# A change to a kernel

A Trainium2 kernel in raw Bass for eight cores. Each change is traced through the code before it is run; then its result is given, and at the end why.

## The inputs

From the reference program:

~~~python
D_MODEL = 1024
BATCH = 8
SEQ = 2048
DEPTH = 2
MEM_LEN = 256
POOL_GROUPS = 4
POOL_GROUP_DIM = D_MODEL // 16
POOL_WIDTH = POOL_GROUPS * POOL_GROUP_DIM
POOL_WINDOWS = (2, 4, 8, 16)
FOX_HEADS = 8
FOX_HEAD_DIM = 64
FOX_WIDTH = FOX_HEADS * FOX_HEAD_DIM
Q_BLOCK = 128
SGU_GROUPS = 4
SGU_GROUP_DIM = D_MODEL // 16
SGU_WIDTH = SGU_GROUPS * SGU_GROUP_DIM
SGU_CHUNK = 128
N_BRANCH = 3
OFF_A = 0
OFF_Q = OFF_A + POOL_WIDTH
OFF_K = OFF_Q + FOX_WIDTH
OFF_V = OFF_K + FOX_WIDTH
OFF_F = OFF_V + FOX_WIDTH
OFF_C = OFF_F + FOX_HEADS
OFF_G = OFF_C + 2 * SGU_WIDTH
N_IN = OFF_G + N_BRANCH * D_MODEL
XATTN_HEADS = 4
XATTN_HEAD_DIM = D_MODEL // XATTN_HEADS
D_FF = 4 * D_MODEL
EPS = 1e-6
NEG = -1e30
kernel_name = "hybrid_pool_fox_sgu_gated_block"
def setup_inputs(seed: int = 0) -> dict:
    key = jax.random.key(seed)
    ks = jax.random.split(key, 24)
    L, D = DEPTH, D_MODEL
    nrm = lambda k, shape, fan_in: jax.random.normal(k, shape, jnp.float32) * (fan_in ** -0.5)
    gain = lambda k, shape: 1.0 + 0.05 * jax.random.normal(k, shape, jnp.float32)
    b_forget = jnp.linspace(1.0, 6.0, FOX_HEADS, dtype=jnp.float32)[None, :] + 0.1 * jax.random.normal(ks[3], (L, FOX_HEADS), jnp.float32)
    return {
        "x": jax.random.normal(ks[0], (BATCH, SEQ, D), jnp.float32),
        "mem": jax.random.normal(ks[1], (BATCH, MEM_LEN, D), jnp.float32),
        "norm_mix_g": gain(ks[2], (L, D)),
        "w_in": nrm(ks[4], (L, D, N_IN), D),
        "b_forget": b_forget,
        "pool_w": nrm(ks[5], (L, POOL_GROUPS, POOL_GROUP_DIM, POOL_GROUP_DIM), POOL_GROUP_DIM),
        "pool_scale": gain(ks[6], (L, POOL_WIDTH)),
        "sgu_norm_g": gain(ks[7], (L, SGU_WIDTH)),
        "sgu_w": nrm(ks[8], (L, SGU_GROUPS, SGU_CHUNK, SGU_CHUNK), SGU_CHUNK),
        "sgu_b": gain(ks[9], (L, SGU_GROUPS, SGU_CHUNK)),
        "w_branch_a": nrm(ks[10], (L, POOL_WIDTH, D), POOL_WIDTH),
        "w_branch_b": nrm(ks[11], (L, FOX_WIDTH, D), FOX_WIDTH),
        "w_branch_c": nrm(ks[12], (L, SGU_WIDTH, D), SGU_WIDTH),
        "b_gate": 0.01 * jax.random.normal(ks[13], (L, N_BRANCH * D), jnp.float32),
        "w_out": nrm(ks[14], (L, D, D), D),
        "norm_xattn_g": gain(ks[15], (L, D)),
        "norm_mem_g": gain(ks[16], (L, D)),
        "w_xq": nrm(ks[17], (L, D, D), D),
        "w_xkv": nrm(ks[18], (L, D, 2 * D), D),
        "w_xo": nrm(ks[19], (L, D, D), D),
        "norm_ffn_g": gain(ks[20], (L, D)),
        "w_ff1": nrm(ks[21], (L, D, D_FF), D),
        "w_ff2": nrm(ks[22], (L, D_FF, D), D_FF),
        "final_norm_g": gain(ks[23], (D,)),
    }
~~~

## The kernel

This version passes the check below. Parts that the changes do not touch are left out, as marked.

~~~python
import numpy as np
from contextlib import ExitStack
import concourse.bass as bass
import concourse.mybir as mybir
from concourse.bass_utils import run_bass_kernel_spmd
F32 = mybir.dt.float32
BF16 = mybir.dt.bfloat16
AF = mybir.ActivationFunctionType
ALU = mybir.AluOpType
D = 1024
S = 2048
DEPTH = 2
MEM = 256
TT = 512
NTT = S // TT
OFF_A, OFF_Q, OFF_K, OFF_V, OFF_F, OFF_C, OFF_G = 0, 256, 768, 1280, 1792, 1800, 2312
N_IN = 5384
EPS = 1e-6
VPL = 61
NV = VPL * DEPTH + 8
C_ID, C_U, C_INV, C_NEG, C_BEFORE, NCST = 0, 128, 256, 288, 416, 544
NWS = 7
PAGE = 256
NHC = 4
COLUMNS = {"proj": 2048, "f": 640, "p1": 2048, "gv": 2048, "gu": 2048, "kv": 2048, "fold": 512, "mix": 600, "turn": 560, "nmm": 512, "wo": 4096,
           "mg": 1024, "mh": 1024, "xs": 8192, "xd": 2048, "xo": 4096, "ff1": 4096}
class Sig:
    def __init__(self, name):
        self.name, self.sem, self.n, self.at = name, None, 0, {}
    def up(self, event, by=1):
        self.n += by
        self.at[event] = self.n
        return by
class Eng:
    def __init__(self, h, dry):
        self.h, self.dry, self.past = h, dry, {}
    def wait_ge(self, sig, event):
        if self.dry:
            return
        v = sig.at[event]
        if self.past.get(sig.name, 0) < v:
            self.past[sig.name] = v
            self.h.wait_ge(sig.sem, v)
class Dry:
    def nothing(self, *a, **k):
        return self
# ... lines 47 to 49 left out
    def __init__(self, items, free=None):
        self.items, self.turn, self.got = list(items), 0, {}
        self.free = {} if free is None else free
    def take(self, user, sig, event):
        i = self.items[self.turn % len(self.items)]
        self.turn += 1
        self.got[user] = (i, self.free.get(i))
        self.free[i] = (sig, event)
class Sigs:
    def __init__(self):
        self.every = []
        def s(name):
            self.every.append(Sig(name))
            return self.every[-1]
# ... lines 64 to 70 left out
        self.square, self.mean, self.rstd = s("square"), s("mean"), s("rstd")
        self.kcopy, self.fexp, self.flog = s("kcopy"), s("fexp"), s("flog")
        self.prob, self.acopy, self.fold = s("prob"), s("acopy"), s("fold")
        self.half, self.tanh, self.gvcopy, self.vrs = s("half"), s("tanh"), s("gvcopy"), s("vrs")
# ... lines 75 to 80 left out
        self.rden, self.tail, self.ao = s("rden"), s("tail"), s("ao")
        self.pair2, self.pooled, self.wbds = s("pair2"), s("pooled"), s("wbds")
        self.cube, self.inner, self.gelu, self.gsq = s("cube"), s("inner"), s("gelu"), s("gsq")
        self.wcm, self.vscaled, self.mixb, self.mixed = s("wcm"), s("vscaled"), s("mixb"), s("mixed")
        self.gated, self.added, self.merged = s("gated"), s("added"), s("merged")
        self.x, self.xpn, self.hid = s("x"), s("xpn"), s("hid")
        self.ginit, self.gsum, self.gpool = s("ginit"), s("gsum"), s("gpool")
        self.xin = [[s("xin0_%d" % dc) for dc in range(8)]]
        for t in range(1, NTT):
            halves = [s("xin%d_%d" % (t, i)) for i in range(4)]
            self.xin.append([halves[dc // 2] for dc in range(8)])
        self.w = [s("w%d" % i) for i in range(NWS)]
        self.staged = [s("staged%d" % i) for i in range(6)]
        self.drounded, self.grounded = s("drounded"), s("grounded")
        self.xadded = s("xadded")
        self.w2nd = [s("w2nd%d" % i) for i in range(NWS)]
        self.wc = [s("wc%d" % i) for i in range(6)]
        self.vecs, self.cst, self.wf, self.wbd, self.wsg, self.sgb = s("vecs"), s("cst"), s("wf"), s("wbd"), s("wsg"), s("sgb")
        self.rows = [s("rows%d" % hc) for hc in range(NHC)]
        self.mem = s("mem")
        self.xsave = [s("xsave%d" % t) for t in range(NTT)]
        self.out = s("out")
def build(n_layers=DEPTH):
    nc = bass.Bass("TRN2", target_bir_lowering=False)
    def din(name, shape):
        return nc.dram_tensor(name, list(shape), F32, kind="ExternalInput").ap()
    xT = din("xT", [8, 128, S])
    memT = din("memT", [8, 128, MEM])
    w_in = din("w_in", [DEPTH, D, N_IN])
    w_qkv = din("w_qkv", [DEPTH, 3, 4, 128, 1024])
    w_f = din("w_f", [DEPTH, 128, 256])
    pool_wbd = din("pool_wbd", [DEPTH, 128, 2, 128])
    sgu_wT = din("sgu_wT", [DEPTH, 128, 4, 128])
    sgub = din("sgub", [DEPTH, 2, 128, 128])
    w_ba = din("w_branch_a", [DEPTH, 256, D])
    w_bb = din("w_branch_b", [DEPTH, 512, D])
    w_bc = din("w_branch_c", [DEPTH, 256, D])
# ... lines 118 to 125 left out
    outT = nc.dram_tensor("outT", [8, 128, S], F32, kind="ExternalOutput").ap()
    xs_t = nc.dram_tensor("xsave", [8, 128, S], F32).ap()
    total = nc.sbuf_top - nc.sbuf_base - 128
    outer = ExitStack()
    outer.enter_context(nc.sbuf_tensor("slab", [128, total], mybir.dt.uint8))
    base0 = nc.sbuf_base - total
    ps = outer.enter_context(nc.psum_tensor("ps", [128, 8, 512], F32))
    names = {}
    top = [(base0 + PAGE - 1) // PAGE * PAGE]
    def at(name, shape, dt, place):
        names[name] = names.get(name, -1) + 1
        return nc.alloc_sbuf_tensor_at("%s%d" % (name, names[name]), list(shape), dt, offset=place)
    def size(shape, dt):
        n = int(np.prod(shape[1:])) * (4 if dt == F32 else 2)
        return (n + PAGE - 1) // PAGE * PAGE
    def new(name, shape, dt):
        place = top[0]
        top[0] += size(shape, dt)
        assert top[0] <= base0 + total, (name, top[0] - base0 - total)
        return at(name, shape, dt, place)
    class Area:
        def __init__(self, start, n):
            self.at, self.end = start, start + n
        def put(self, name, shape, dt):
            place = self.at
            self.at += size(shape, dt)
            assert self.at <= self.end, (name, self.at - self.end)
            return at(name, shape, dt, place)
    XR = top[0]
    top[0] += 65536
    A = new("A", [128, 8, S], BF16)
    MR = top[0]
    top[0] += 32768
    CR = top[0]
    top[0] += 32768
    WS = top[0]
# ... lines 162 to 165 left out
    TB = top[0]
# ... lines 167 to 181 left out
    before = new("before", [128, 128], BF16)
# ... lines 183 to 193 left out
    MT = xa.at
# ... lines 195 to 217 left out
    wcm = mr.put("wcm", [128, 4, 128], BF16)
# ... lines 219 to 230 left out
    P3 = at("P3", [128, 3, 512], BF16, CR + 12288)
    G = at("G", [128, 8, D], BF16, CR)
    H = at("H", [128, 8, D], BF16, CR + 16384)
# ... lines 234 to 236 left out
    def col(i):
        return vecs[:, i:i + 1]
    def cols(t):
        return slice(t * TT, (t + 1) * TT)
    def at3(a, c):
        return a.rearrange("p (a c) -> p a c", c=c)
# ... lines 243 to 246 left out
        def __init__(self, items, oldest=False):
            self.last = 0
            self.items, self.turn, self.oldest = [i if isinstance(i, tuple) else (i,) for i in items], 0, oldest
    every8, low4, low7, fb, xob = Banks(range(8)), Banks(range(4)), Banks(range(7)), Banks((6, 7), True), Banks((6, 7))
# ... lines 251 to 253 left out
    def take(ring, user, sig, event):
        if ring.oldest:
            item = min([i for i in ring.items if i[0] not in held], key=lambda i: ended.get(i[0], -1))
            assert ended.get(item[0], -1) < len(plan) + 1
        else:
            while any(b in held for b in ring.items[ring.turn % len(ring.items)]):
                ring.turn += 1
            item = ring.items[ring.turn % len(ring.items)]
            ring.turn += 1
        ended[item[0]] = 1e9 if ring.oldest else 0
        ring.last = item[0]
        bank[user] = (item[0], [bank_free[b] for b in item if b in bank_free])
        for b in item:
            bank_free[b] = (sig, event)
# ... lines 268 to 274 left out
    def begin_loads():
        while wanted and slots:
            name = wanted.pop(0)
            w_at[name] = slots.pop(0)
            plan.append(("load", name))
            if name[0] == "qkv" and name[3] == 2:
                for which in range(3):
                    plan.append(("load2", name[:3] + (which,)))
    def want(name, pieces, done, after=()):
        w_src[name] = (pieces, after)
        ending[done[0]] = (name, done[1], done[2])
        wanted.append(name)
    def step(*what):
        if what[0] == "free":
            held.discard(what[1])
            return
        plan.append(what)
        if what in ending:
            name, sig, event = ending[what]
            slots.append((w_at[name][0], (sig, event)))
            begin_loads()
    def steps(*whats):
        for what in whats:
            step(*what)
    def cols256(src, q):
        return [(slice(0, 8), slice(0, 256), src[:, q * 256:q * 256 + 256])]
    def norm(n, src, gcol, dst, ready, ring, tw=TT, pair=(), dst_free=()):
        norm_of[n] = (src, gcol, dst, ready, tw, pair, dst_free, 8 if not pair else 2 if n in QUADS else 4)
        ring_of[n] = ring
        Rsr.take(n, s.normed, (n, 7))
    def nsq(n, lo=0, hi=8):
        pair = norm_of[n][5]
        for i in range(lo, hi):
            if pair:
                if norm_of[n][7] == 2 and i % 2 == 0:
                    Tr.take(("nsq", n, i), s.dsum, (n, "quad", i // 4))
                else:
                    Tr.take(("nsq", n, i), s.gsum if pair[i // 2] == "pool" else s.dsum, (n, i // 2))
                step("nsq", n, i)
            else:
                Sqr.take((n, i), s.pnorm, (n, i))
                step("nsq", n, i)
    def nadd(n, lo, hi):
        for j in range(lo, hi):
            if norm_of[n][7] == 4:
                Sqr.take((n, j), s.pnorm, (n, j))
            step("nadd", n, j)
    def nsum(n, j):
        Sqr.take((n, j), s.pnorm, (n, j))
        step("nsum", n, j)
    def nmm(n, lo=0, hi=None):
        if lo == 0 and n in ring_of:
            take(ring_of[n], ("norm", n), s.rstd, n)
            held.add(bank["norm", n][0])
        for j in range(lo, norm_of[n][7] if hi is None else hi):
            step("nmm", n, j)
    def nend(n):
        step("nrs", n)
        held.discard(bank["norm", n][0])
        ended[bank["norm", n][0]] = len(plan)
        for dc in range(8):
            step("nout", n, dc)
    def sides(n):
        q, o, w = (0.8, 1, 3) if n[:2] == ("mix", 0) else (1.6, 2, 6)
        if norm_of[n][7] == 2:
            units = [(2.4, lambda: nsq(n, 0, 2)), (2.4, lambda: (nadd(n, 0, 1), nsq(n, 2, 4))), (2.4, lambda: nadd(n, 1, 2)),
                     (2.4, lambda: (nsum(n, 0), nsq(n, 4, 6))), (2.4, lambda: (nadd(n, 2, 3), nsq(n, 6, 8))), (2.4, lambda: nadd(n, 3, 4)),
                     (3, lambda: nsum(n, 1)), (8, lambda: nmm(n, 0, 2))]
        elif norm_of[n][5]:
            units = [(3.4, lambda: nsq(n, 0, 2))] + [(3.4, lambda i=i: (nadd(n, i - 1, i), nsq(n, 2 * i, 2 * i + 2))) for i in (1, 2, 3)]
            units += [(3.4, lambda: nadd(n, 3, 4)), (4, lambda: nmm(n, 0, 4))]
        else:
            units = [(q, lambda: nsq(n, 0, 2)), (q, lambda: nsq(n, 2, 4))]
            units += [(q, lambda i=i: (nmm(n, i, i + 1), nsq(n, i + 4, i + 5) if i < 4 else None)) for i in range(8)]
        def mean():
            step("nrs", n)
            held.discard(bank["norm", n][0])
            ended[bank["norm", n][0]] = len(plan)
        return units + [(0, mean)] + [(o if dc else w, lambda dc=dc: step("nout", n, dc)) for dc in range(8)]
# ... lines 354 to 367 left out
    def weight(groups):
        return sum(f[0] for f in groups)
    QUADS = [("xat", 0, 0), ("xat", 0, 1), ("xat", 1, 0), ("xat", 1, 1), ("mix", 1, 0), ("mix", 1, 1), ("mix", 1, 2), ("fin", 0, 0), ("fin", 1, 0)]
    PAIR = ("pool", "dve", "pool", "dve")
    def work(a):
        n = 0
        for st in plan[a:]:
            if st[0] == "score":
                n += 2 * (512 - max(0, st[4] - 4 * st[3]) * 128)
            elif st[0] == "value":
                n += 2 * 72 * (4 - max(0, st[4] - 4 * st[3]))
            elif st[0] == "ff2":
                n += 8 * st[6]
            else:
                n += COLUMNS.get(st[0], 0)
        return n / 1000
    def mix_norm(l, t, ring):
        n = ("mix", l, t)
        if l == 0:
            ready, free = [(s.xin[t][dc], "first") for dc in range(8)], []
        else:
            ready = [(s.x, ("ff2", l - 1, 3, dc, t, 0)) for dc in range(8)]
            free = [(s.ff1, (l - 1, 3, 3, 1, t))]
        norm(n, lambda dc: xt[t][:, dc, :], l * VPL, lambda dc: A[:, dc, cols(t)], ready, ring,
             pair=PAIR if l and t < 3 else (), dst_free=free)
        return n
    def x_norm(what, l, t, ring, pair):
        n = (what, l, t)
        if what == "xat":
            ready, gcol, free = [(s.x, ("wo", l, dc, t)) for dc in range(8)], l * VPL + 36, (s.gate, (l, 7, t, 2))
        else:
            ready, gcol, free = [(s.x, ("xo", l, dc, t)) for dc in range(8)], l * VPL + 52, (s.xscore, (l, t, 3))
        norm(n, lambda dc: xt[t][:, dc, :], gcol, lambda dc: A[:, dc, cols(t)], ready, ring, pair=pair, dst_free=[free])
        return n
    def qkv(l, hc, t, ring, parts="qkv"):
        def one(what):
            e = (l, hc, t)
            take(ring, (what,) + e, {"q": s.qdone, "k": s.kcopy if hc == 0 else s.kdone, "v": s.vdone}[what], e)
            return [[("proj", what, l, hc, t, 0)], [("proj", what, l, hc, t, 1)]], []
        return [(2, lambda what=what: one(what)) for what in parts]
    def forget(l):
        def one():
            take(fb, ("f", l), s.scan, (l, "off"))
            return [[("f", l, 0)], [("f", l, 1), ("flog", l)]], [[], [], [("before", l), ("fparts", l), ("rows", l, 0)]]
        return [(2, one)]
    def pooling(l):
        def one(fc, t):
            take(fb, ("p1", l, fc, t), s.acopy, (l, fc, t))
            return [[("p1", l, fc, t, 0)], [("p1", l, fc, t, 1)]], [[], [("psum", l, fc, t)], [], [], [], [("pdiff", l, fc, t)]]
        return [(2, lambda fc=fc, t=t: one(fc, t)) for fc in range(2) for t in range(NTT)]
    def gelu(e):
        take(fb, e, s.half, e)
        Tr.take(("t1",) + e, s.gelu, e)
        Tr.take(("t2",) + e, s.gelu, e)
    def gate_v(l):
        def one(cp):
            e = ("gv", l, cp)
            gelu(e)
            return [[e + (0,)], [e + (1,), ("half",) + e]], [[("cube",) + e], [], [("tanh",) + e], [("gelu",) + e], [("gvsq", l, cp)]]
        return [(2, lambda cp=cp: one(cp)) for cp in range(8)]
    def gate_u(l):
        def one(fc, t):
            e = ("gu", l, fc, t)
            gelu(e)
            return [[e + (0,)], [e + (1,), ("half",) + e]], [[("cube",) + e], [], [("tanh",) + e], [("gelu",) + e]]
        return [(2, lambda fc=fc, t=t: one(fc, t)) for fc in range(2) for t in range(NTT)]
    def mixes(l):
        def one(fc, t):
            e = ("mix", l, fc, t)
            take(fb, e, s.mixb, e)
            Tr.take(e, s.mixed, e[1:])
            return [[e]], []
        return [(1, lambda fc=fc, t=t: one(fc, t)) for fc in range(2) for t in range(NTT)]
    def kvs(l):
        def one(i):
            take(fb, ("kv", l, i), s.kvcopy, (l, i))
            return [[("kv", l, i, 0)], [("kv", l, i, 1)]], []
        return [(2, lambda i=i: one(i)) for i in range(8)]
    def mem_norm(l, flow):
        n = ("mem", l, 0)
        norm_of[n] = (lambda dc: mT[:, dc, :], l * VPL + 44, lambda dc: hm[:, dc, :], [(s.mem, l)] * 8, MEM, PAIR, [], 4)
        def sums():
            take(fb, ("norm", n), s.rstd, n)
            Rsr.take(n, s.normed, (n, 7))
            nmm(n, 0, 4)
            step("nrs", n)
            ended[fb.last] = len(plan)
        def begin():
            at = flow.beat + 2
            for i in range(4):
                flow.behind.setdefault(at + i, []).append(lambda i=i: (nsq(n, 2 * i, 2 * i + 2), nadd(n, i, i + 1)))
            flow.behind.setdefault(at + 7, []).append(sums)
            for dc in range(8):
                flow.behind.setdefault(at + 13 + dc, []).append(("nout", n, dc))
        return [(0, [begin])]
    def one_step(*what):
        return [(0, [what])]
    def both(a, c):
        out, k = [], 0
        for i, f in enumerate(a):
            while k < len(c) and k * len(a) < i * len(c):
                out.append(c[k])
                k += 1
            out.append(f)
        return out + c[k:]
    class Flow:
        def __init__(self):
            self.beat, self.behind, self.jobs, self.pieces, self.pooled = 0, {}, [], [], 0
            self.given, self.bank = set(), 0
        def add(self, jobs):
            self.jobs += jobs
        def left(self):
            return len(self.pieces) + sum(n for n, _ in self.jobs)
# ... lines 481 to 501 left out
        def next(self):
            self.beat += 1
            self.do(self.behind.pop(self.beat, ()))
        def do(self, whats):
            for what in whats:
                if isinstance(what, tuple):
                    step(*what)
                else:
                    what()
        def finish(self):
            while self.pieces or self.jobs:
                self.piece()
                self.next()
            while self.behind:
                self.next()
    def attention(l, flow, jobs):
        done = 0
        blocks = [(hc, Qi, kj) for hc in range(NHC) for Qi in range(NTT) for kj in range(4 * Qi + 4)]
        per = len(blocks) // NHC
        def cost(b):
            nq = 4 - max(0, b[2] - 4 * b[1])
            return nq * 0.4
# ... lines 524 to 554 left out
                    def turn(e=(l, hc, Qi)):
                        take(fb, ("turn",) + e, s.ao, e)
                        step("turn", *e)
                        ended[fb.last] = len(plan)
# ... lines 559 to 602 left out
    def mixer(l):
        flow = Flow()
        def run_with(jobs, units):
            flow.add(jobs)
            count = flow.left()
            def one():
                flow.piece()
                flow.next()
            weave([(2.05, one)] * count, units, 2)
        if l == 0:
            n = mix_norm(0, 0, fb)
            for i in range(8):
                nsq(n, i, i + 1)
                nmm(n, i, i + 1)
            nend(n)
            run_with(qkv(l, 0, 0, low4), sides(mix_norm(0, 1, fb)))
            step("init", l, 1)
            step("gvw", l)
            step("poolw", l)
            run_with(qkv(l, 1, 0, low4, "qk") + qkv(l, 0, 1, low4) + qkv(l, 1, 0, low4, "v"), sides(mix_norm(0, 2, fb)))
            step("consts")
            run_with(qkv(l, 1, 1, low4) + qkv(l, 0, 2, low4), sides(mix_norm(0, 3, fb)))
        else:
            run_with(qkv(l, 0, 0, low4) + qkv(l, 1, 0, low4, "qk") + qkv(l, 0, 1, low4), sides(mix_norm(l, 3, fb)))
            step("init", l, 1)
            step("gvw", l)
            step("poolw", l)
            run_with(forget(l) + qkv(l, 1, 0, low4, "v") + qkv(l, 1, 1, low4) + qkv(l, 0, 2, low4), [])
        step("mload", l)
        run_with((forget(l) if l == 0 else []) + qkv(l, 1, 2, low4) + qkv(l, 0, 3, low4) + mem_norm(l, flow), [])
        def allqkv(hc, t0=0, t1=NTT):
            return [f for t in range(t0, t1) for f in qkv(l, hc, t, fb)]
        def rows(hc):
            return one_step("rows", l, hc)
        more = one_step("wf", l + 1) if l + 1 < n_layers else []
        pool_ = pooling(l)
        jobs = [rows(1) + allqkv(1, 3) + one_step("wcm", l) + one_step("init", l, 2)
                + one_step("wbds", l) + both(allqkv(2), pool_[:3] + gate_v(l) + kvs(l)[:4]) + rows(2) + more
                + one_step("vrs", l), [],
                pool_[3:5] + both(allqkv(3), pool_[5:]) + rows(3), both(kvs(l)[4:], gate_u(l) + mixes(l))]
        attention(l, flow, jobs)
        step("xback", l)
        for j in range(8):
            for t in range(NTT):
                for br in range(3):
                    e = (l, j, t, br)
                    take(every8, ("gate",) + e, s.sig, e)
                    Txr.take(("gate",) + e, s.added if br == 1 else s.merged, (l, j, t))
                    step("gate", *e)
                if j == t == 0:
                    take(every8, ("turn", l, 3, 3), s.ao, (l, 3, 3))
                    step("turn", l, 3, 3)
                if j % 2 == t == 0:
                    take(every8, ("fold", l, j // 2), s.fold, (l, j // 2))
                    step("fold", l, j // 2)
# ... lines 658 to 662 left out
    def cross(l):
        def wo(t, ring, lo=0, hi=8):
            for j in range(lo, hi):
                take(ring, ("wo", l, t, j), s.x, ("wo", l, j, t))
                step("wo", l, t, j)
        def mem_g(hh):
            for dp in range(4):
                take(every8, ("mg", l, hh, dp), s.gcopy, (l, hh, dp))
                step("mg", l, hh, dp)
        def mem_h(hh):
            for mc in range(2):
                for n in range(2):
                    take(every8, ("mh", l, hh, mc, n), s.hcopy, (l, hh, mc, n))
                    step("mh", l, hh, mc, n)
        def wos(t, ring):
            return [(4.1, lambda j=j: wo(t, ring, j, j + 1)) for j in range(8)]
        def gs(hh):
            return [(4.2, lambda: mem_g(hh))]
        def hs(hh):
            return [(4.1, lambda: mem_h(hh))]
        wo(0, every8)
        w1, w2 = wos(1, every8), wos(2, every8)
        weave(gs(0) + w1[:2] + gs(1) + w1[2:4] + gs(2) + w1[4:6] + gs(3) + w1[6:], sides(x_norm("xat", l, 0, every8, PAIR)))
        weave(hs(0) + w2[:3] + hs(1) + w2[3:6] + hs(2) + w2[6:] + hs(3), sides(x_norm("xat", l, 1, every8, PAIR)))
        step("xback3", l)
        def xs(t, hh):
# ... lines 689 to 702 left out
        def xd(t, two):
            take(acc, ("xd", l, t, two), s.xpn, (l, t, 2 * two + 1))
            step("xd", l, t, two)
        def xo(t, lo=0, hi=8):
            for j in range(lo, hi):
                take(xob, ("xo", l, t, j), s.x, ("xo", l, j, t))
                step("xo", l, t, j)
        def xss(t, *hhs):
            return [(8.2, lambda hh=hh: xs(t, hh)) for hh in hhs]
        def xds(t, two):
            return [(2, lambda: xd(t, two))]
        def xos(t, lo=0, hi=8):
            return [(4.1, lambda j=j: xo(t, j, j + 1)) for j in range(lo, hi)]
        def xns(t, hh):
            return [(0, lambda: step("xn", l, t, hh))]
# ... lines 718 to 731 left out
        def ff1(fg, q, jj, t, ring):
            e = (l, fg, q, jj, t)
            take(ring, ("ff1",) + e, s.relu, e)
            Tfr.take(("ff1",) + e, s.hid, e)
            step("ff1", *e)
        def ff1_tile(fg, t, ring, lo=0, hi=8):
            for k in range(lo, hi):
                ff1(fg, k // 2, k % 2, t, ring)
        def ff2(fg, j, t, c0=0, w=TT):
            take(every8, ("ff2", l, fg, j, t, c0), s.x, ("ff2", l, fg, j, t, c0))
            step("ff2", l, fg, j, t, c0, w)
        def xo(t, lo=0, hi=8):
            for j in range(lo, hi):
                take(xob, ("xo", l, t, j), s.x, ("xo", l, j, t))
                step("xo", l, t, j)
        def ff1s(fg, t, ring, lo=0, hi=8):
            return [(4.1, lambda k=k: ff1(fg, k // 2, k % 2, t, ring)) for k in range(lo, hi)]
        def ff2s(fg, t, c0=0, w=TT):
            return [(8 * w / 1000, lambda j=j: ff2(fg, j, t, c0, w)) for j in range(8)]
# ... lines 751 to 769 left out
        def after_norm(t, c0, w):
            if not last:
                return mix_norm(l + 1, t, every8)
            n = ("fin", t, c0)
            part = lambda dc: xt[t][:, dc, c0:c0 + w]
            norm(n, part, VPL * DEPTH, part, [(s.x, ("ff2", l, 3, dc, t, c0)) for dc in range(8)], every8, tw=w, pair=PAIR if w == TT else ())
            return n
# ... lines 777 to 807 left out
    BY_DVE = (0,)
    def tensor_program(h, dry):
        e = Eng(h, dry)
        mm = h.matmul
        def freed(user):
            for sig, event in bank[user][1]:
                e.wait_ge(sig, event)
            return bank[user][0]
        def weights(name):
            i = w_at[name][0]
            e.wait_ge(s.w[i], name)
            return i
        for st in plan:
# ... lines 821 to 834 left out
            elif k == "proj":
                what, l, hc, t, half = st[1:]
                name = ("qkv", l, hc // 2, "qkv".index(what))
                i = w_at[name][0]
                if l == 0 and hc < 2:
                    i6 = 3 * hc + "qkv".index(what)
                    e.wait_ge(s.drounded if i6 in BY_DVE else s.grounded, i6)
                else:
# ... lines 843 to 845 left out
                if what != "v":
                    for dc in range(4 * half, 4 * half + 4):
                        e.wait_ge(s.normed, (("mix", l, t), dc))
                        m = mm(ps[:, b, :], lhsT=w[:, hc % 2, dc, :], rhs=A[:, dc, cols(t)], start=dc == 0, stop=dc == 7)
                else:
                    e.wait_ge(s.normed, (("mix", l, t), 7))
# ... lines 852 to 857 left out
            elif k == "f":
# ... lines 859 to 861 left out
                for dc in range(4 * half, 4 * half + 4):
                    for t in range(NTT):
                        e.wait_ge(s.normed, (("mix", l, t), dc))
                        m = mm(ps[32 * t:32 * t + 32, b, :], lhsT=wf1[:, dc, :], rhs=A[:, dc, cols(t)], start=dc == 0, stop=dc == 7,
                               tile_position=(0, 32 * t))
                if half == 1:
                    m.then_inc(s.pforget.sem, s.pforget.up(l))
            elif k == "before":
                l = st[1]
                e.wait_ge(s.const, 0)
                e.wait_ge(s.scan, (l, "tot3"))
                for i in range(3):
                    m = mm(ps[:, bank["f", l][0], 0:1], lhsT=before[:, :], rhs=tot3[:, i:i + 1], start=i == 0, stop=i == 2)
                m.then_inc(s.pbefore.sem, s.pbefore.up(l))
            elif k == "score":
                l, hc, Qi, kj = st[1:]
                b = freed(st)
                n0 = max(0, kj - 4 * Qi) * 128
                n, c0, diag = TT - n0, Qi * TT + n0, kj >= 4 * Qi
                e.wait_ge(s.qdone, (l, hc, Qi))
                e.wait_ge(s.kcopy if hc == 0 else s.kdone, (l, hc, kj // 4))
                e.wait_ge(s.rows[hc], l)
                if diag:
                    e.wait_ge(s.const, 0)
                for hi in range(2):
                    m = mm(ps[:, b + hi, 0:n], lhsT=kT[hc][hi][0:70, kj * 128:kj * 128 + 128], rhs=qT[hc][hi][0:70, c0:c0 + n],
                           start=True, stop=not diag)
                    if diag:
                        m = mm(ps[:, b + hi, 0:128], lhsT=ident_bf[:, :], rhs=negmask_bf[:, :], start=False, stop=True)
                m.then_inc(s.score.sem, s.score.up((l, hc, Qi, kj)))
            elif k == "value":
                l, hc, Qi, kj = st[1:]
                if kj == 0:
                    freed(("acc", l, hc, Qi))
                    e.wait_ge(s.ginit, (l, hc if hc < 3 else 1))
                b = bank["acc", l, hc, Qi][0]
                n0 = max(0, kj - 4 * Qi) * 128
                e.wait_ge(s.vdone, (l, hc, kj // 4))
                e.wait_ge(s.prob, (l, hc, Qi, kj))
                p_ = pb[pbr.got[l, hc, Qi, kj][0]]
                for hi in range(2):
                    for qb in range(n0 // 128, 4):
                        m = mm(ps[:, b + hi, qb * 65:qb * 65 + 65], lhsT=p_[:, hi, qb * 128 - n0:qb * 128 - n0 + 128],
                               rhs=vz[hc][:, kj, hi, :], start=kj == 0 and qb == 0, stop=kj == 4 * Qi + 3, skip_group_check=True)
                m.then_inc(s.value.sem, s.value.up((l, hc, Qi, kj)))
            elif k == "turn":
                b = freed(st)
# ... lines 909 to 914 left out
            elif k == "p1":
# ... lines 916 to 919 left out
                for dc in range(4 * half, 4 * half + 4):
                    m = mm(ps[:, b, :], lhsT=w[:, dc, fc * 128:fc * 128 + 128], rhs=A[:, dc, cols(t)], start=dc == 0, stop=dc == 7)
                if half == 1:
                    m.then_inc(s.ppool.sem, s.ppool.up((l, fc, t)))
# ... lines 924 to 949 left out
            elif k == "mix":
                l, fc, t = st[1:]
                b = freed(st)
                e.wait_ge(s.wcm, l)
                e.wait_ge(s.vscaled, l)
                for cc in range(4):
# ... lines 956 to 1073 left out
    def scalar_program(h, dry):
        e = Eng(h, dry)
        act = h.activation
        def freed(got):
            if got[1] is not None:
                e.wait_ge(*got[1])
            return got[0]
        e.wait_ge(s.ones, 0)
        act(out=rstd[0][:, 0:1], in_=ones_bf[:, 0:1], func=AF.Ln, scale=1.0, bias=0.0)
        for st in plan:
# ... lines 1084 to 1109 left out
            elif k == "flog":
# ... lines 1111 to 1116 left out
                e.wait_ge(s.fexp, l)
                act(out=E2[:, :], in_=ps[:, b, :], func=AF.Ln, scale=1.0, bias=1.0).then_inc(s.flog.sem, s.flog.up(l))
            elif k == "score":
                l, hc, Qi, kj = st[1:]
                b = bank[st][0]
                n = TT - max(0, kj - 4 * Qi) * 128
                p_ = pb[freed(pbr.got[l, hc, Qi, kj])]
                e.wait_ge(s.score, (l, hc, Qi, kj))
                act(out=p_[:, :, 0:n], in_=ps[:, b:b + 2, 0:n], func=AF.Exp, scale=1.0, bias=0.0).then_inc(s.prob.sem, s.prob.up((l, hc, Qi, kj)))
            elif k == "p1" and st[4] == 1:
                l, fc, t, _ = st[1:]
# ... lines 1128 to 1201 left out
    def vector_program(h, dry):
        e = Eng(h, dry)
        tt, stt, ts, copy = h.tensor_tensor, h.scalar_tensor_tensor, h.tensor_scalar, h.tensor_copy
        def freed(got):
            if got[1] is not None:
                e.wait_ge(*got[1])
            return got[0]
# ... lines 1209 to 1215 left out
        for st in plan:
# ... lines 1217 to 1252 left out
            elif k == "proj" and st[5] == 1 and not (st[1] == "k" and st[3] == 0):
# ... lines 1254 to 1266 left out
                elif what == "q":
                    for hi in range(2):
                        a = ts(out=qT[hc][hi][0:64, cols(t)], in0=ps[hi * 64:hi * 64 + 64, b, :], scalar1=0.125, scalar2=None, op0=ALU.mult,
                               op1=ALU.bypass)
                    a.then_inc(s.qdone.sem, s.qdone.up((l, hc, t)))
                else:
                    for hi in range(2):
                        a = copy(kT[hc][hi][0:64, cols(t)], ps[hi * 64:hi * 64 + 64, b, :])
                    a.then_inc(s.kdone.sem, s.kdone.up((l, hc, t)))
            elif k == "flog":
                l = st[1]
                e.wait_ge(s.flog, l)
                h.tensor_tensor_scan(out=E2[:, :], data0=E2[:, :], data1=E2[:, :], initial=0.0, op0=ALU.add, op1=ALU.max).then_inc(
                    s.scan.sem, s.scan.up((l, "sum")))
# ... lines 1281 to 1287 left out
                tt(out=tot3[:, 2:3], in0=tot[:, 0:1], in1=tot3[:, 1:2], op=ALU.subtract).then_inc(s.scan.sem, s.scan.up((l, "tot3")))
            elif k == "fparts":
                l = st[1]
                e.wait_ge(s.pbefore, l)
                copy(off[:, :], ps[:, bank["f", l][0], 0:1]).then_inc(s.scan.sem, s.scan.up((l, "off")))
                e.wait_ge(s.scan, (l, "off"))
                ts(out=P3[:, 0, :], in0=E2[:, :], scalar1=off[:, 0:1], scalar2=None, op0=ALU.add, op1=ALU.bypass).then_inc(
                    s.scan.sem, s.scan.up((l, 3)))
                e.wait_ge(s.scan, (l, 3))
                stt(out=E2[:, :], in0=E2[:, :], scalar=off[:, 0:1], in1=P3[:, 0, :], op0=ALU.add, op1=ALU.subtract).then_inc(
                    s.scan.sem, s.scan.up((l, 4)))
                e.wait_ge(s.scan, (l, 4))
                copy(P3[:, 1, :], E2[:, :]).then_inc(s.scan.sem, s.scan.up((l, 5)))
                e.wait_ge(s.scan, (l, 5))
                tt(out=P3[:, 2, :], in0=E2[:, :], in1=P3[:, 1, :], op=ALU.subtract).then_inc(s.frow.sem, s.frow.up(l))
            elif k == "tail":
                l, hc, Qi = u = st[1:]
                b = bank[("acc",) + u][0]
                i = freed(onr.got[u])
                o_, rc = onb[i], rcb[i]
                e.wait_ge(s.value, u + (4 * Qi + 3,))
                acc4 = ps[:, b:b + 2, 0:260].rearrange("p b (q c) -> p b q c", c=65)
                h.reciprocal(out=rc[:, :, :], in_=acc4[:, :, :, 64]).then_inc(s.rden.sem, s.rden.up(u))
                e.wait_ge(s.rden, u)
                tt(out=o_[:, :, :, :].rearrange("p q b c -> p b q c"), in0=acc4[:, :, :, 0:64],
                   in1=rc[:, :, :].unsqueeze(3).broadcast_to([128, 2, 4, 64]), op=ALU.mult).then_inc(s.tail.sem, s.tail.up(u))
            elif k == "turn":
                l, hc, Qi = u = st[1:]
                e.wait_ge(s.turned, u)
                copy(ao[:, hc, cols(Qi)], ps[:, bank[st][0], :]).then_inc(s.ao.sem, s.ao.up(u))
            elif k == "wbds":
                l = st[1]
                e.wait_ge(s.wbd, l)
                for fc in range(2):
                    a = ts(out=wbd[:, fc, :], in0=wbf[:, fc, :], scalar1=col(l * VPL + 32 + fc), scalar2=None, op0=ALU.mult, op1=ALU.bypass)
                a.then_inc(s.wbds.sem, s.wbds.up(l))
            elif k == "psum":
                l, fc, t = u = st[1:]
                o, hh = 16 + t * TT, 14 if fc == 1 else 2
                e.wait_ge(s.acopy, u)
                e.wait_ge(s.ginit, (l, "aT"))
                if was is not None:
                    e.wait_ge(s.gpool, was)
                    e.wait_ge(s.pooled, was[:3])
                was = u + (3 if fc else 1,)
                tt(out=sA[:, 16 - hh:16 + TT], in0=aT[:, o - hh:o + TT], in1=aT[:, o - hh - 1:o + TT - 1],
                   op=ALU.add).then_inc(s.pair2.sem, s.pair2.up(u))
            elif k == "pdiff":
                l, fc, t = u = st[1:]
                o = 16 + t * TT
                d_ = pa[:, fc, cols(t)]
                e.wait_ge(s.score, (l, 0, t, 4 * t + 3))
                e.wait_ge(s.pair2, u)
                e.wait_ge(s.gpool, u + (3 if fc else 1,))
                for p0, buf, win in ((0, sA, 8 if fc else 2), (64, sB, 16 if fc else 4)):
                    q = slice(p0, p0 + 64)
                    a = stt(out=d_[q, :], in0=buf[q, 16:16 + TT], scalar=1.0 / win, in1=aT[q, o:o + TT], op0=ALU.mult, op1=ALU.subtract)
                    if t == 0:
                        a.then_inc(s.pooled.sem, s.pooled.up(u + (p0, 0)))
# ... lines 1347 to 1349 left out
                        e.wait_ge(s.pooled, u + (p0, 1))
                        a = tt(out=d_[q, 0:16], in0=t16[q, :], in1=aT[q, 16:32], op=ALU.subtract)
                a.then_inc(s.pooled.sem, s.pooled.up(u))
            elif k == "cube":
# ... lines 1354 to 1386 left out
            elif k == "wcm":
# ... lines 1388 to 1390 left out
                tt(out=wcm[:, :, :], in0=wsg[:, :, :], in1=umat[:, :].unsqueeze(1).broadcast_to([128, 4, 128]),
                   op=ALU.mult).then_inc(s.wcm.sem, s.wcm.up(l))
                e.wait_ge(s.wcm, l)
            elif k == "mix":
                l, fc, t = st[1:]
# ... lines 1396 to 1410 left out
            elif k == "merge":
# ... lines 1412 to 1417 left out
                e.wait_ge(s.gated, u + (2,))
                tt(out=mg[:, j, cols(t)], in0=ta[:, :], in1=tc[:, :], op=ALU.add).then_inc(s.merged.sem, s.merged.up(u))
            elif k == "wo":
                l, t, j = st[1:]
# ... lines 1422 to 1437 left out
            elif k == "ff1":
# ... lines 1439 to 1442 left out
                e.wait_ge(s.relu, st[1:])
                tt(out=hid[:, 2 * q + jj, cols(t)], in0=t_[:, :], in1=t_[:, :], op=ALU.mult).then_inc(s.hid.sem, s.hid.up(st[1:]))
            elif k == "ff2":
                l, fg, j, t, c0, tw = st[1:]
# ... lines 1447 to 1451 left out
    def gpsimd_program(h, dry):
# ... lines 1453 to 1455 left out
        def alone(sig, event):
            if mine[0] is not None:
                e.wait_ge(*mine[0])
            mine[0] = (sig, event)
        for st in plan:
# ... lines 1461 to 1482 left out
            elif k == "load" and st[1][:3] != ("qkv", 0, 0):
# ... lines 1484 to 1496 left out
                else:
                    to = wide[i] if name[0] in ("mg", "mh") else wsl[i]
                    for a, b, src in pieces:
                        h.dma_start(out=to[:, a, b], in_=src.rearrange("(kc p) n -> p kc n", p=128)).then_inc(s.w[i].sem, s.w[i].up(name, 16))
            elif k == "load2" and st[1][1:3] != (0, 0):
                name = st[1]
# ... lines 1503 to 1548 left out
                def shifted(dst, src, by, keep, i):
                    alone(s.gpool, u + (i,))
                    h.tensor_tensor(out=dst[:, 16 - keep:16 + TT], in0=src[:, 16 - keep:16 + TT], in1=src[:, 16 - keep - by:16 + TT - by],
                                    op=ALU.add).then_inc(s.gpool.sem, s.gpool.up(u + (i,)))
# ... lines 1553 to 1564 left out
    def sync_program(h, dry):
        e = Eng(h, dry)
        dma = h.dma_start
        def first(t):
            n = 2 if t else 1
            for dc in range(0, 8, n):
                dma(out=xt[t][:, dc:dc + n, :], in_=xT[dc:dc + n, :, cols(t)].rearrange("d p c -> p d c")).then_inc(
                    s.xin[t][dc].sem, s.xin[t][dc].up("first", 16))
        def heads(hc):
            for i in range(3 * hc, 3 * hc + 3):
                dma(out=stage[i][:, :, :], in_=w_qkv[0, i % 3, hc].rearrange("p (kc n) -> p kc n", n=128)).then_inc(
                    s.staged[i].sem, s.staged[i].up(0, 16))
        first(0)
        dma(out=vecs[:, :], in_=vecs_d).then_inc(s.vecs.sem, s.vecs.up(0, 16))
        heads(0)
        first(1)
        heads(1)
        first(2)
        dma(out=ctmp[:, :], in_=cst_d).then_inc(s.cst.sem, s.cst.up(0, 16))
        first(3)
        def back(l, t):
            n = 2 if t else 1
            if l:
                e.wait_ge(s.xsave[t], l - 1)
            for dc in range(0, 8, n):
                dma(out=xt[t][:, dc:dc + n, :], in_=(xs_t if l else xT)[dc:dc + n, :, cols(t)].rearrange("d p c -> p d c")).then_inc(
                    s.xin[t][dc].sem, s.xin[t][dc].up((l, "back"), 16))
        for st in plan:
            k = st[0]
            if k == "rows":
                l, hc = st[1:]
                e.wait_ge(s.frow, l)
                e.wait_ge(s.ginit, (l, hc if hc < 3 else 1))
                if hc == 3:
                    e.wait_ge(s.score, (l, 1, 3, 15))
                for t in range(NTT):
                    for hi in range(2):
                        p = 32 * t + 2 * hc + hi
                        for to, r in ((qT[hc][hi], 64), (kT[hc][hi], 67)):
                            dma(out=to[r:r + 3, cols(t)], in_=P3[p:p + 1, :, :]).then_inc(s.rows[hc].sem, s.rows[hc].up(l, 16))
            elif k == "gvw":
                l = st[1]
                if l:
                    e.wait_ge(s.ff2, (l - 1, 3, 7, 3, 0))
                dma(out=wsg[:, :, :], in_=sgu_wT[l]).then_inc(s.wsg.sem, s.wsg.up(l, 16))
                for fc in range(2):
                    dma(out=bT[:, fc, :], in_=sgub[l, fc]).then_inc(s.sgb.sem, s.sgb.up(l, 16))
            elif k == "mload":
                l = st[1]
                e.wait_ge(s.normed, (("mix", l, 3), 7))
                if l:
                    e.wait_ge(s.xsave[3], l - 1)
                for dc in range(8):
                    dma(out=mT[:, dc, :], in_=memT[dc]).then_inc(s.mem.sem, s.mem.up(l, 16))
            elif k == "xback":
                l = st[1]
                e.wait_ge(s.value, (l, 3, 3, 15))
                for t in range(3):
# ... lines 1623 to 1629 left out
            elif k == "save":
                l, t = st[1:]
                for dc in range(8):
                    e.wait_ge(s.x, ("ff2", l, 3, dc, t, 0))
                    dma(out=xs_t[dc, :, cols(t)], in_=xt[t][:, dc, :]).then_inc(s.xsave[t].sem, s.xsave[t].up(l, 16))
            elif k == "store":
                t, c0, tw = st[1:]
                n = 2 if tw < TT and c0 + tw == TT else 4
                for d0 in range(0, 8, n):
                    e.wait_ge(s.normed, (("fin", t, c0), d0 + n - 1))
                    dma(out=outT[d0:d0 + n, :, t * TT + c0:t * TT + c0 + tw].rearrange("d p c -> p d c"), in_=xt[t][:, d0:d0 + n, c0:c0 + tw]).then_inc(
                        s.out.sem, s.out.up("all", 16))
        e.wait_ge(s.out, "all")
# ... lines 1643 to 1647 left out
    with ExitStack() as es:
        for sig in s.every:
            if sig.at:
                sig.sem = es.enter_context(nc.semaphore("s_" + sig.name))
        block = es.enter_context(nc.Block())
        @block.tensor
        def _(h):
            tensor_program(h, False)
        @block.scalar
        def _(h):
            scalar_program(h, False)
        @block.vector
        def _(h):
            vector_program(h, False)
        @block.gpsimd
        def _(h):
            gpsimd_program(h, False)
        @block.sync
        def _(h):
            sync_program(h, False)
# ... lines 1668 to 1689 left out
    def fm(a):
        a = np.asarray(a, np.float32)
        return a.reshape(-1, 128).T
# ... lines 1693 to 1731 left out
def core_inputs(inp, b):
    x = np.asarray(inp["x"], np.float32)[b]
    m = np.asarray(inp["mem"], np.float32)[b]
    return {
        "xT": np.ascontiguousarray(x.T).reshape(8, 128, S),
        "memT": np.ascontiguousarray(m.T).reshape(8, 128, MEM),
    }
_NC_CACHE = {}
# ... lines 1740 to 1755 left out
~~~

## The check

Each version is built for the chip and then run in the instruction-level simulator with its race detector on. The run must end, and the outputs must be finite and agree with the reference within bounds. A version can fail by a data race, a semaphore race, a deadlock, NaN or inf, wrong values, a read of memory that it has not written, or a refusal by the build. The simulator fills memory that was never written with NaN and refuses most reads of bytes that still belong to an earlier tile. The race detector takes semaphore waits and drains, with what follows from them, as order. Queue order serves between TensorE's matmuls and transposes, except in the row-tile case below; on another engine it does not order a compute instruction's write after an earlier compute instruction's read, whatever the distance. It also counts as data races, when nothing orders them, two engines on one PSUM bank and 32-partition quadrant, reads included; two matmuls from different row tiles of one tiling mode into one bank and quadrant; and two Pool instructions in which different Q7 cores both read or both write the same 16 partitions, the cores being counted from each operand's start partition. A wait on an engine's compute instruction covers its earlier compute instructions. Most reads of SBUF or PSUM bytes last written under another tensor's name are refused, padding included.

## Change 1, to the kernel above

~~~diff
--- before.py
+++ after.py
@@ -96,7 +96,7 @@
         self.w2nd = [s("w2nd%d" % i) for i in range(NWS)]
         self.wc = [s("wc%d" % i) for i in range(6)]
         self.vecs, self.cst, self.wf, self.wbd, self.wsg, self.sgb = s("vecs"), s("cst"), s("wf"), s("wbd"), s("wsg"), s("sgb")
-        self.rows = [s("rows%d" % hc) for hc in range(NHC)]
+        self.rows = [[s("rows%d_%d" % (hc, t)) for t in range(NTT)] for hc in range(NHC)]
         self.mem = s("mem")
         self.xsave = [s("xsave%d" % t) for t in range(NTT)]
         self.out = s("out")
@@ -408,7 +408,7 @@
     def forget(l):
         def one():
             take(fb, ("f", l), s.scan, (l, "off"))
-            return [[("f", l, 0)], [("f", l, 1), ("flog", l)]], [[], [], [("before", l), ("fparts", l), ("rows", l, 0)]]
+            return [[("f", l, 0)], [("f", l, 1), ("flog", l)]], [[], [], [], [], [("before", l), ("fparts", l), ("rows", l, 0)]]
         return [(2, one)]
     def pooling(l):
         def one(fc, t):
@@ -621,15 +621,15 @@
             step("poolw", l)
             run_with(qkv(l, 1, 0, low4, "qk") + qkv(l, 0, 1, low4) + qkv(l, 1, 0, low4, "v"), sides(mix_norm(0, 2, fb)))
             step("consts")
-            run_with(qkv(l, 1, 1, low4) + qkv(l, 0, 2, low4), sides(mix_norm(0, 3, fb)))
+            run_with(qkv(l, 1, 1, low4, "qk") + qkv(l, 0, 2, low4), sides(mix_norm(0, 3, fb)))
         else:
             run_with(qkv(l, 0, 0, low4) + qkv(l, 1, 0, low4, "qk") + qkv(l, 0, 1, low4), sides(mix_norm(l, 3, fb)))
             step("init", l, 1)
             step("gvw", l)
             step("poolw", l)
-            run_with(forget(l) + qkv(l, 1, 0, low4, "v") + qkv(l, 1, 1, low4) + qkv(l, 0, 2, low4), [])
+            run_with(qkv(l, 1, 0, low4, "v") + forget(l) + qkv(l, 1, 1, low4) + qkv(l, 0, 2, low4), [])
         step("mload", l)
-        run_with((forget(l) if l == 0 else []) + qkv(l, 1, 2, low4) + qkv(l, 0, 3, low4) + mem_norm(l, flow), [])
+        run_with((qkv(l, 1, 1, low4, "v") + forget(l) if l == 0 else []) + qkv(l, 1, 2, low4) + qkv(l, 0, 3, low4) + mem_norm(l, flow), [])
         def allqkv(hc, t0=0, t1=NTT):
             return [f for t in range(t0, t1) for f in qkv(l, hc, t, fb)]
         def rows(hc):
@@ -880,7 +880,8 @@
                 n, c0, diag = TT - n0, Qi * TT + n0, kj >= 4 * Qi
                 e.wait_ge(s.qdone, (l, hc, Qi))
                 e.wait_ge(s.kcopy if hc == 0 else s.kdone, (l, hc, kj // 4))
-                e.wait_ge(s.rows[hc], l)
+                e.wait_ge(s.rows[hc][Qi], l)
+                e.wait_ge(s.rows[hc][kj // 4], l)
                 if diag:
                     e.wait_ge(s.const, 0)
                 for hi in range(2):
@@ -1314,6 +1315,9 @@
             elif k == "turn":
                 l, hc, Qi = u = st[1:]
                 e.wait_ge(s.turned, u)
+                if hc == 3 and Qi == 0:
+                    for t in range(NTT):
+                        e.wait_ge(s.rows[3][t], l)
                 copy(ao[:, hc, cols(Qi)], ps[:, bank[st][0], :]).then_inc(s.ao.sem, s.ao.up(u))
             elif k == "wbds":
                 l = st[1]
@@ -1601,7 +1605,7 @@
                     for hi in range(2):
                         p = 32 * t + 2 * hc + hi
                         for to, r in ((qT[hc][hi], 64), (kT[hc][hi], 67)):
-                            dma(out=to[r:r + 3, cols(t)], in_=P3[p:p + 1, :, :]).then_inc(s.rows[hc].sem, s.rows[hc].up(l, 16))
+                            dma(out=to[r:r + 3, cols(t)], in_=P3[p:p + 1, :, :]).then_inc(s.rows[hc][t].sem, s.rows[hc][t].up(l, 16))
             elif k == "gvw":
                 l = st[1]
                 if l:
~~~

### Trace

1. The diff, hunk by hunk.
 - `self.rows` becomes 4x4 semaphores, `rows0_0` to `rows3_3`, instead of four.
 - `forget` puts `before`, `fparts` and `rows l,0` into the fifth follow-up list instead of the third.
 - Layer 0: the v projection of (hc 1, t 1) moves behind `mload`, ahead of `forget`. Layer 1: the v projection of (1, 0) moves ahead of `forget`.
 - TensorE `score` waits on `rows[hc][Qi]` and `rows[hc][kj // 4]`.
 - VectorE `turn` for hc 3, Qi 0 waits on all four `rows[3][t]`.
 - SyncE increments `rows[hc][t]`.

2. Semaphore supply. Twelve are added. The printed `s(...)` calls make about 101; the left-out lines 64 to 70 and 75 to 80 are 13 lines, and at four names each would give about 50. That is near 165, against the 256 on the core, of which some are reserved. `s()` appends each one to `every`, which the allocation loop walks, so each new `Sig` with events receives a `sem`.

3. Counts. For one (hc, t) the loops run hi = 0, 1 and two destinations, so four DMAs of 16: 64 in layer 0 and 128 after layer 1. `sig.at[l]` is overwritten by each `up(l)` and ends at 64, then 128. A wait on event l therefore demands the full total of all four DMAs. The Trainium skill's DMA page warns that an intermediate value says nothing about which bytes landed; only the complete total is used here.

4. Can layer 1 increments meet a layer 0 wait? Layer 1 rows follow `e.wait_ge(s.frow, 1)`, which VectorE raises in `fparts` after its layer 0 `turn` waits. The layer 1 projections and forget also follow the layer 0 scores on TensorE, through `before` and `pbefore`. Both waiters have passed 64 before the first layer 1 increment.

5. What a score reads. It takes `kT[hc][hi][0:70, kj*128 ...]` and `qT[hc][hi][0:70, c0:c0 + n]`. First trip, Qi 0, kj 0: both operands lie in chunk 0, and `rows[hc][0]` covers them. Middle, Qi 2, kj 5: q columns 1024 to 1535 are chunk 2, k columns 640 to 767 are chunk 1; the waits are on `[2]` and `[1]`. Last, Qi 3, kj 15: c0 = 1536+384 = 1920, chunk 3, and k columns 1920 to 2047, also chunk 3. q rows 64 to 66 and k rows 67 to 69 come from the DMAs. The remaining rows come from `init`; SyncE waits on `ginit` before any of these DMAs, so that order carries through. Every byte has its wait.

6. Which orders rested on "a score has run, so every chunk has landed"? One candidate is `pdiff`: `e.wait_ge(s.score, (l, 0, t, 4 * t + 3))` before writing `pa[:, fc, cols(t)]`. The address of `pa` is not printed. A wait that depends on t like this fits a store over the queries of hc 0 in the same columns, since k chunks are still read by later Qi. The score of Qi = t waited on `rows[0][t]`, precisely the DMAs into those columns. Later chunks' DMAs touch other columns. Under that layout no write meets a pending DMA.

7. A second candidate is P3. It sits at CR+12288 and takes 3*512*2 = 3072 bytes. The address of `ao` is left out, but four hc slices of 4096 bytes starting at CR would put hc 3 exactly at 12288. Formerly the first hc 3 score waited on all rows of hc 3 before `ao[:, 3, ...]` could be written. Now score (3,0,0) needs chunk 0 only, while DMAs of chunks 1 to 3 may still read P3. The added loop in `turn`, `for t in range(NTT): e.wait_ge(s.rows[3][t], l)`, precedes the first `copy(ao[:, hc, cols(Qi)], ...)` of hc 3. Qi 1 to 3 come later on the same queue, and the waits precede them too. For hc 0 to 2, the Qi 0 to 3 scores wait on every chunk before hc 3 begins. P3 is protected.

8. Does that new VectorE wait hang? Rows of hc 3 need `frow`, `ginit` and `score (l, 1, 3, 15)`, all earlier than the hc 3 scores. Once SyncE passes them it issues all 16 DMAs without another wait. Score (3,0,0) already requires the first four, and nothing among the remaining ones depends on VectorE's later work. It ends.

9. Rows of hc 3 overwrite the shared q and k tensors of hc 1. The guard `score (l, 1, 3, 15)` stays; by then TensorE has waited on `rows[1][0..3]`, so the earlier DMAs into those rows are ordered before the new ones.

10. The delayed `before` reuses the forget bank: `ps[:, bank["f", l][0], 0:1]`. Could another user take that bank first? Its TensorE wait would be on `scan (l, "off")`, which needs `before` further down the same queue, a hang. Takers of banks 6 and 7 through `fb` matter. Layer 0: after `forget` come six `low4` jobs of two pieces, banks 0 to 3, then `mem_norm`, whose sums fall nine beats after that. Layer 1: six `low4` jobs follow as well. The delay grows by two beats, against about twelve free ones. `piece` is left out, but no printed taker falls in that gap.

11. The chain itself: `flog` on ScalarE, the scan on VectorE up to `tot3`, `before` waiting on `tot3`, `fparts` waiting on `pbefore`, rows waiting on `frow`. Plan order of these five is unchanged. In layer 1, rows 0 still precedes `mload` on SyncE, since the run has 16 pieces and the follow-up falls well inside it; in layer 0 it still follows `mload`.

12. The moved v projections. Both read A after `normed (("mix", l, t), 7)` and weights that stay through hc 1, t 3 inside attention. Each is issued once: layer 0 (1,1) as "qk" then "v", layer 1 (1,0) "qk" then "v". They precede the attention values, which wait on `vdone`. `run_with` recomputes its count from `flow.left()`; `weave` is left out.

13. Weighing. No fault follows from the printed lines. The riskiest new access is the `ao` write of hc 3 beside DMAs still reading P3, closed by the four `s.rows[3][t]` waits in `turn`; next is the `pa` write, covered per chunk. The remaining risk lies in left-out users of the old ordering. The forecast is that the version passes.

Verdict before the run: it passes the check (chance of passing: 87 in 100).

### Result

The version passed the check. It also gave the right result on a Trainium2 chip.

## Why change 1 passed

A near version failed with a data race:

~~~text
RaceCondition: Single-core race (core 0)
WRITE(ao0_154) without proper synchronization with prior op READ(P30_162) that updates s_rows3_2 to 32, but this WRITE only waited on s_rows3_2 >= 0. The prior op is SDMA packets on HWDGE queue of SP (qSPDynamicHW) engines 0,1,2 (#96 on engine 0).
Prior Instruction I-25219 :  SP DMACopy out=[dt.bfloat16@kT0_102_set+138240:[[2048, 3], [1, 1], [1, 512]]] in=[dt.bfloat16@P30_162_set+107520:[[1536, 1], [512, 3], [1, 512]]] queue=qSPDynamicHW mode=Copy oob_is_err=True cce_op=AluOpType.bypass single_packet=False ant_dge_precooked=False  update:S[s_rows3_2]+=16
[cut]
~~~

From that version to this one (the hunks that bear on the fault; 4 others are left out):

~~~diff
--- before.py
+++ after.py
@@ -1316,4 +1316,7 @@
                 l, hc, Qi = u = st[1:]
                 e.wait_ge(s.turned, u)
+                if hc == 3 and Qi == 0:
+                    for t in range(NTT):
+                        e.wait_ge(s.rows[3][t], l)
                 copy(ao[:, hc, cols(Qi)], ps[:, bank[st][0], :]).then_inc(s.ao.sem, s.ao.up(u))
             elif k == "wbds":
~~~

The change gives each 512-column chunk its own `rows` semaphore. Score (3, 0, 0) then waits for chunk 0 only, while SyncE's DMAs for chunks 1 to 3 of hc 3 may still be reading `P3`. VectorE's first hc 3 `turn` writes `ao`, whose bytes the message shows overlapping `P3`. In the starting kernel, `e.wait_ge(s.rows[hc], l)` before any hc 3 score covered all 16 DMAs of that hc.

The near version has the split semaphores but lacks the wait in `turn`. Its message names a write of `ao0_154` against the `P30_162` read of I-25219, which raises `s_rows3_2` to 32 and of which the write had waited for `>= 0`. Offset 107520 divided by 1536 is partition 70 = 32·2 + 2·3 + 0: chunk 2, hc 3, hi 0. A count of 32 marks the second DMA of that chunk, the k copy. The writing turn is likely Qi 0 or 1; the message is cut.

Here `for t in range(NTT): e.wait_ge(s.rows[3][t], l)` makes VectorE wait for all four full counts before that copy. The deciding rule, from the check, is that semaphore waits order accesses; the DMA page agrees that only the full increment shows completion.

The trace in hindsight. The forecast was right. Step 7 decided it: it found the `P3` and `ao` overlap and the added waits that close it, and the near version's message confirms the overlap. Step 5 has one false sentence, which does not touch the outcome: it gives all the remaining rows to `init`, but rows 0 to 63 of q and k come from the projections, and the score's waits on `qdone` and on `kcopy` or `kdone` order them. Only q rows 67 to 69 and k rows 64 to 66 are left for `init`. Recounted: 64 per chunk and layer, 128 after the second, 16 DMAs per hc, 12 added semaphores, 16 pieces in the layer 1 run.

Steps 6, 7 and 9 guess placements that are not printed (`pa`, `ao`, the tensors hc 3 shares); step 2 estimates left-out names; steps 7, 10 and 12 lean on the left-out parts of `attention`, `piece` and `weave`. The result settles, for this version, the doubts about semaphore supply, a hang over the forget bank and the `pa` stores. The chip run also gave the right result.

To carry over. When one completion semaphore is split per chunk, list each later write over the DMAs' source buffer that the old whole-count wait ordered indirectly, and check that it is now ordered after every chunk, by its engine's own waits or through another engine's.
